# Two transformer blocks: recurrent mixer, expert retrieval, two-branch attention, feed-forward

A Trainium2 kernel in Tile, and a series of changes to it. Each change is traced through the code, then its result is given.

Activations are mostly kept feature-major as 128-partition tiles, and large products split each fp32 operand into a rounded part `hi` and a remainder `lo` that TensorE multiplies into PSUM. The retrieval layer runs `s_block` over 128 blocks of `peer_ut` while `gates` builds routing weights and `gather_dma` fetches one table row per partition; activations of blocks from `LEAD` to `NS - 1` go out to `st_d` and come back through `s_again`. The attention part has one branch with a supplied bias and one whose mask `sel` is made by `select`, with rotary embedding done in `rotate`. Tiles come from pools in which all tiles of a tag share `bufs` slots, and readers and writers of the same bytes are ordered by tracked dependencies. One stretch of the retrieval layer is scheduled by hand, in the order in which the code writes it.

## The inputs

The reference program's inputs, by name, type and shape:

~~~text
x: float32 [1, 512, 1024]
norm1_w: float32 [1, 1024]
w_in: float32 [1, 1024, 2464]
shift_mu: float32 [1, 2, 1952]
w0: float32 [1, 2, 512]
w_up: float32 [1, 2, 64, 512]
a0: float32 [1, 2, 512]
a_up: float32 [1, 2, 64, 512]
g_up: float32 [1, 160, 512]
k_k: float32 [1, 512]
k_a: float32 [1, 512]
r_k: float32 [1, 8, 64]
ln_x_w: float32 [1, 512]
ln_x_b: float32 [1, 512]
pool_w: float32 [1, 4, 128, 128]
pool_scale: float32 [1, 512]
w_out: float32 [1, 1024, 1024]
norm2_w: float32 [1, 1024]
peer_wq: float32 [1, 1024, 2048]
peer_keys: float32 [1, 8, 2, 128, 128]
peer_u: float32 [1, 16384, 1024]
peer_v: float32 [1, 16384, 1024]
norm_f_w: float32 [1024]
n1_g_2: float32 [1, 1024]
ffn1_w_in_2: float32 [1, 1024, 5632]
ffn1_w_out_2: float32 [1, 2816, 1024]
n2_g_2: float32 [1, 1024]
w_in_2: float32 [1, 1024, 4936]
rel_bias_2: float32 [1, 8, 257]
w_branch_a_2: float32 [1, 512, 1024]
w_branch_b_2: float32 [1, 512, 1024]
w_out_2: float32 [1, 1024, 1024]
n3_g_2: float32 [1, 1024]
ffn2_w_in_2: float32 [1, 1024, 5632]
ffn2_w_out_2: float32 [1, 2816, 1024]
nf_g_2: float32 [1024]
~~~

## The kernel

This version passes the check below. Parts that the changes do not touch are left out, as marked.

~~~python
import math
from contextlib import ExitStack
import concourse.bass as bass
import concourse.tile as tile
from concourse import mybir
from concourse._compat import with_exitstack
F32 = mybir.dt.float32
F32R = mybir.dt.float32r
I32 = mybir.dt.int32
U32 = mybir.dt.uint32
AF = mybir.ActivationFunctionType
ALU = mybir.AluOpType
AX = mybir.AxisListType
PSUM = bass.MemoryType.PSUM
T = 512
D = 1024
KD = 8
NH = 8
CH = 64
LAM = math.exp(-0.5)
VEC = [
    ("norm1_w", 8), ("norm2_w", 8), ("norm_f_w", 8), ("n1_g_2", 8), ("n2_g_2", 8), ("n3_g_2", 8),
# ... lines 23 to 25 left out
VOFF = {}
# ... lines 27 to 30 left out
NVEC = _o
C_BO, C_CEN, C_MX, C_ML, C_RSF, C_I2, C_E32, C_M16, C_IND = 0, 128, 256, 384, 448, 960, 1024, 1056, 1088
NCST = 1090
# ... lines 34 to 39 left out
def tile_two_blocks(ctx: ExitStack, tc: tile.TileContext, a: dict, out: bass.AP):
    nc = tc.nc
    V, S, G, PE = nc.vector, nc.scalar, nc.gpsimd, nc.tensor
    def mk(c, name, bufs, space=None, side=None):
        kw = dict(space=space) if space is not None else {}
        return c.enter_context(tc.tile_pool(name=name, bufs=bufs, side=side, reuse_waits="tile", **kw))
    const = mk(ctx, "const", 1)
    ident = const.tile([128, 128], F32, name="ident")
    vec = const.tile([128, NVEC], F32, name="vec")
    nc.sync.dma_start(vec, a["vec"])
    ones = const.tile([128, 128], F32, name="ones")
    table = const.tile([128, 1], F32, name="table")
    V.memset(ones, 1.0)
    def vv(name, j):
        o = VOFF[name] + j
        return vec[:, o:o + 1]
    def split_r(hi, lo, src, eng):
        S.activation(hi, src, AF.Copy)
        eng.tensor_sub(lo, src, hi)
    nb = mk(ctx, "nb", 2)
    def scaled_split(hi, lo, x, g, eng=None):
        S.activation(hi, x, AF.Copy, scale=g)
        (eng or V).scalar_tensor_tensor(lo, x, g, hi, op0=ALU.mult, op1=ALU.subtract)
    def add_squares(acc, pool, tag, x, k, scale=1.0, bufs=None, eng=None):
# ... lines 64 to 66 left out
        sq = pool.tile([128, D if bufs else T], F32, tag=tag, name="sq", bufs=bufs)[:, :T]
# ... lines 68 to 75 left out
    def inv_rms(ps, eps, mean=1.0 / D):
        ms = nb.tile([128, 4], F32, tag="ms", name="ms")
        V.tensor_scalar(ms, ps[:, :4], mean, eps, op0=ALU.mult, op1=ALU.add)
        S.activation(ms, ms, AF.Sqrt)
        rs = nb.tile([128, 4], F32, tag="rs", name="rs", bufs=3)
        V.reciprocal(rs, ms)
        return rs
    def spread(ps, rs, pool):
# ... lines 84 to 86 left out
        rb = pool.tile([128, T], F32, tag="rb", name="rb")
        S.activation(rb, ps, AF.Copy)
        return rb
    class Lin:
        def __init__(self, pool, w, kd, loeng=None, bufs=3, rbufs=None, part=KD, k0=0):
            self.pool, self.w, self.kd, self.loeng, self.bufs = pool, w, kd, loeng or G, bufs
            self.rbufs, self.part, self.k0 = rbufs or bufs, part, k0
            self.parts = [(k, min(part, kd - k)) for k in range(0, kd, part)]
            self.ready = {}
        def load(self, *fs):
            for p, f in [(p, f) for p in range(len(self.parts)) for f in fs]:
                k0, n = self.parts[p]
                raw = self.pool.tile([128, self.part, 128], F32, tag="wraw", name="wraw", bufs=self.rbufs)
                nc.sync.dma_start(raw[:, :n], self.w[f, :, self.k0 + k0:self.k0 + k0 + n, :])
                hi = self.pool.tile([128, self.part, 128], F32R, tag="whi", name="whi", bufs=self.bufs)
                lo = self.pool.tile([128, self.part, 128], F32R, tag="wlo", name="wlo", bufs=self.bufs)
                split_r(hi[:, :n], lo[:, :n], raw[:, :n], self.loeng)
                self.ready[f, p] = (hi, lo)
# ... lines 105 to 125 left out
    dram = ctx.enter_context(tc.tile_pool(name="dram", bufs=1, space=bass.MemoryType.DRAM))
    xdram = a["xT"].rearrange("(k p) t -> p k t", p=128)
    x1_d = dram.tile([128, KD, T], F32, name="x1_d")
    cx1 = ctx.enter_context(ExitStack())
    with ExitStack() as c1:
        pooled_d = dram.tile([4, 128, T], F32, name="pooled_d")
        gate_d = dram.tile([4, 128, T], F32, name="gate_d")
# ... lines 133 to 138 left out
        def psb(p=ppb):
            return p.tile([128, 512], F32, tag="ps", name="ps")
        cst = lw.tile([128, NCST], F32, name="cst")
        bones = cst[:, C_BO:C_BO + 128]
        ident2 = cst[:, C_I2:C_I2 + 64]
        lora = lw.tile([128, 2, T], F32, name="lora")
        mu = lw.tile([128, 16], F32, name="mu")
        V.tensor_add(mu, vec[:, VOFF["mu0"]:VOFF["mu0"] + 16], vec[:, VOFF["mu1"]:VOFF["mu1"] + 16])
        V.tensor_scalar(mu, mu, -1.0, 1.0, op0=ALU.mult, op1=ALU.add)
        oma = lw.tile([128, 4], F32, name="oma")
        V.tensor_scalar(oma, vec[:, VOFF["k_a"]:VOFF["k_a"] + 4], -1.0, 1.0, op0=ALU.mult, op1=ALU.add)
        nkk_ = lw.tile([128, 4], F32, name="nkk_")
# ... lines 151 to 155 left out
        hi = hp_.tile([128, KD, T], F32R, name="hi")
        lo = hp_.tile([128, KD, T], F32R, name="lo")
        pad = hp_.tile([128, T + 2], F32, name="pad")
# ... lines 159 to 162 left out
        with ExitStack() as c3:
            xp = mk(c3, "xp", 2)
            for k in range(KD):
                xk = xp.tile([128, T], F32, tag="xk", name="xk", bufs=4)
                nc.sync.dma_start(xk, xdram[:, k, :])
                if k == 0:
                    lin.load(*order[:2])
                    acc = xp.tile([128, T], F32, name="acc", bufs=1)
# ... lines 171 to 177 left out
        lin.mm_rows([(first_ps[n], order[n]) for n in range(2)], hi, lo)
        def shifted(ps, f, dst, m=128):
            V.tensor_mul(pad[:m, 1:T + 1], ps[:m, :], rb1[:m])
            S.activation(dst, pad[:m, 1:T + 1], AF.Copy, scale=mu[:m, f:f + 1])
            V.scalar_tensor_tensor(dst, pad[:m, 0:T], vv("mu0", f)[:m], dst, op0=ALU.mult, op1=ALU.add)
            V.scalar_tensor_tensor(dst, pad[:m, 2:T + 2], vv("mu1", f)[:m], dst, op0=ALU.mult, op1=ALU.add)
        sig = [tw.tile([m, T], F32, name=f"sig{m}") for m in (128, 32)]
        def gate():
            for i in range(4):
                gup = tw.tile([128, 2, 128], F32, tag="gup", name="gup", bufs=2)
# ... lines 188 to 192 left out
                gt = tw.tile([128, T], F32, tag="sh", name="gt", bufs=2)
                S.activation(gt, pg, AF.Copy)
                nc.sync.dma_start(gate_d[i], gt)
        def pooling(g, ps):
            p = tw.tile([128, T + 32], F32, tag="pool0", name="pool0")
# ... lines 198 to 200 left out
            q = tw.tile([128, T + 32], F32, tag="pool1", name="pool1")
            q2 = tw.tile([128, T + 32], F32, tag="pool2", name="pool2")
# ... lines 203 to 207 left out
            ic = tw.tile([128, T], F32, tag="ic", name="ic")
# ... lines 209 to 212 left out
            pw = tw.tile([128, 128], F32, tag="pw", name="pw")
# ... lines 214 to 216 left out
            pl = tw.tile([128, T], F32, tag="sh", name="pl", bufs=2)
# ... lines 218 to 220 left out
        rkv_d = dram.tile([3, 3, 128, T], F32, name="rkv_d")
        def w_in(n):
# ... lines 223 to 230 left out
            if f < 12:
                n, i = "rkv"[f // 4], f % 4
                if i == 0:
                    t = rkv[n, i] = lw.tile([128, T], F32, tag=n, name=n, bufs=3 if n == "v" else 1)
                    shifted(ps, f, t)
                else:
                    t = tw.tile([128, T], F32, tag="sh", name="sh", bufs=2)
                    shifted(ps, f, t)
                    nc.sync.dma_start(rkv_d[f // 4, i - 1], t)
            elif f == 12:
                t = tw.tile([128, T], F32, tag="sh", name="sh", bufs=2)
# ... lines 242 to 245 left out
            elif f < 16:
                m = 128 if f == 14 else 32
                t = tw.tile([128, T], F32, tag="sh", name="sh", bufs=2)
# ... lines 249 to 257 left out
        Q = {}
# ... lines 259 to 262 left out
        def c8(ap):
            return ap.rearrange("p (c t) -> p c t", t=64)
        def mm2(ps, w_, x_, start=True, stop=True):
            for j in (0, 64):
                PE.matmul(ps[j:j + 64], w_[j:j + 64], x_[j:j + 64], start=start, stop=stop, tile_position=(j, j))
        def c4(ps):
            return ps.rearrange("p (c t) -> p c t", t=128)
        mlow = cst[:, C_ML:C_ML + 64]
        mx = cst[:, C_MX:C_MX + 128]
        def head_scale(pp, sq, eps):
# ... lines 273 to 276 left out
            rs = tp.tile([128, 2, 8], F32, tag=f"rs{eps is None}", name="rs", bufs=2)
# ... lines 278 to 291 left out
        def front(i):
            pool = slots[i % 3][0]
            qd = Q[i] = {}
            if i:
                for q, n in enumerate("rkv"):
                    rkv[n, i] = lw.tile([128, T], F32, tag=n, name=n, bufs=3 if n == "v" else 1)
                    nc.sync.dma_start(rkv[n, i], rkv_d[q, i - 1])
            rT, kT, vT = rkv["r", i], rkv["k", i], rkv["v", i]
            wup = lw.tile([128, 4, 128], F32, tag="wup", name="wup", bufs=1)
            nc.sync.dma_start(wup, a["wa_up"][i])
            rbo = tp.tile([128, 128], F32, tag="rbo", name="rbo")
            G.tensor_scalar(rbo, bones, vv("r_k", i), None, op0=ALU.mult)
            sq = tp.tile([128, T], F32, tag="e2", name="sq")
            S.activation(sq, kT, AF.Square, scale=vv("k_k", i))
            nkk = tp.tile([128, T], F32, tag="nkk", name="nkk")
# ... lines 307 to 309 left out
            for d in range(2):
                for n, (tag, b) in enumerate((("sg", "w0"), ("at", "a0"))):
                    pz = psb(ppf)
                    PE.matmul(pz, wup[:, d * 2 + n, :], lora[:, n, :], start=True, stop=True)
                    t = tp.tile([128, T], F32, tag=tag, name=tag, bufs=2)
                    S.activation(t, flip(pz) if d else pz, AF.Sigmoid, bias=vv(b, d * 4 + i))
                    sga.append(t)
            gl = qd["gl"] = pool.tile([128, 2, 8, 128], F32, tag="gl", name="gl")
            rr = []
            for d in range(2):
                u = qd[d] = {}
                sg, at = sga[d * 2:d * 2 + 2]
                def fl(ap):
                    return flip(ap) if d else ap
                cs = tp.tile([128, T], F32, tag="e2", name="cs")
                V.tensor_tensor_scan(cs, cst[:, C_RSF:C_RSF + T], sg, 0.0, op0=ALU.mult, op1=ALU.add)
                en = tp.tile([128, T], F32, tag="e3", name="en")
                S.activation(en, cs, AF.Exp, scale=LAM)
                ex = tp.tile([128, 8, 65], F32, tag="e4", name="e4")
                G.memset(ex[:, :, 0:1], 1.0)
                S.activation(ex[:, :, 1:65], c8(cs), AF.Exp, scale=-LAM)
                za = tp.tile([128, 8, 64], F32, tag="za", name="za", bufs=2)
                V.tensor_mul(za, c8(fl(nkk)), ex[:, :, 0:64])
                rd = u["rd"] = pool.tile([128, 8, 128], F32, tag=f"rd{d}", name="rd")
# ... lines 334 to 336 left out
                kb = tp.tile([128, 8, 128], F32, tag="kb", name="kb")
                bt = tp.tile([128, T], F32, tag="bt", name="bt")
# ... lines 339 to 343 left out
                r_ = tp.tile([128, T], F32, tag="sg", name="r_", bufs=2)
                G.tensor_mul(r_, at, fl(rT))
                rr.append(r_)
                x_ = u["x"] = pool.tile([128, 8, 128], F32, tag=f"x{d}", name="x")
                kc = u["kc"] = pool.tile([128, 8, 128], F32, tag=f"kc{d}", name="kc")
                at_ = u["at"] = pool.tile([128, 8, 64], F32, tag=f"at{d}", name="at")
# ... lines 350 to 371 left out
            bon = qd["bon"] = tp.tile([128, T], F32, tag="bon", name="bon", bufs=3)
            V.tensor_mul(bon, pb, vT)
        def invert(i):
            qd = Q[i]
            lc = qd["gl"][:, :, :, 64:128]
            ld = inv.tile([128, 32, 32], F32, tag="ld", name="ld")
# ... lines 378 to 382 left out
            lr = inv.tile([128, 32, 32], F32, tag="lr", name="lr")
            V.transpose(lr.rearrange("p t s -> p s t"), ld.rearrange("p m s -> p s m"))
            lo16 = inv.tile([128, 16, 32], F32, tag="lo16", name="lo16")
            G.tensor_mul(lo16, ld[:, :16, :], mlo[:, None, :].to_broadcast([128, 16, 32]))
            tr = inv.tile([128, 32, 32], F32, tag="tr", name="tr")
# ... lines 388 to 397 left out
            for n in range(15):
                nt, ns = 15 - n, n + 1
                tm = inv.tile([128, 128], F32, tag="tm", name="tm")
# ... lines 401 to 403 left out
            dt = inv.tile([128, 32, 32], F32, tag="ld", name="dt")
            V.transpose(dt.rearrange("p m t -> p t m"), tr)
            dn = inv.tile([128, 32, 32], F32, tag="lr", name="dn")
            V.transpose(dn.rearrange("p m s -> p s m"), tr.rearrange("p t s -> p s t"))
            th = qd["th"] = slots[i % 3][0].tile([128, 8, 2, 64], F32, tag="th", name="th")
            G.memset(th, 0.0)
            def m3(ps):
                return ps.rearrange("p (m s) -> p m s", s=32)
            def block(q, c0):
                return th[qsl[q], :, :, c0:c0 + 32].rearrange("p c d s -> p d c s")
# ... lines 414 to 418 left out
            p1 = inv.tile([128, 16, 32], F32, tag="lo16", name="p1")
# ... lines 420 to 427 left out
            tn = inv.tile([128, 2, 16, 32], F32, tag="tr", name="tn")
# ... lines 429 to 450 left out
        def solve(i):
# ... lines 452 to 455 left out
            vf = tp.tile([128, T], F32, tag="vf", name="vf")
# ... lines 457 to 487 left out
        def chain(i):
# ... lines 489 to 499 left out
            pzs = ppz.tile([128, 2, 2, 64], F32, tag="pz", name="pzs")
# ... lines 501 to 508 left out
        def back(i):
            qd = Q.pop(i)
            po = qd["po"]
            gt = tp.tile([128, T], F32, tag="gt", name="gt")
            nc.sync.dma_start(gt, gate_d[i])
            o = yt[i] = yb.tile([128, T], F32, tag="y", name="y") if i < 3 else tp.tile([128, T], F32, tag="nkk", name="y")
# ... lines 515 to 518 left out
            sq = tp.tile([128, T], F32, tag="vf", name="sq")
# ... lines 520 to 558 left out
        xt = xp.tile([128, KD, T], F32, name="xt")
        for k in range(0, KD, 2):
            nc.sync.dma_start(xt[:, k:k + 2, :], xdram[:, k:k + 2, :])
        wp = mk(c1, "wp3", 1)
        def split2(k, src, xh, xl, eng):
            split_r(xh[:, k, :], xl[:, k, :], src, eng)
        def project(k0, n, xh, xl, done=False):
            lin = Lin(wp, a["w_out"], n, bufs=3, part=4, k0=k0)
            for f in range(KD):
# ... lines 568 to 573 left out
        def operand():
            return [wp.tile([128, 4, T], F32R, tag=n, name=n) for n in ("ph", "pl")]
        ph, pl = operand()
        for k in range(4):
            t = wp.tile([128, T], F32, tag="pd", name="pd")
# ... lines 579 to 590 left out
        hu = xu.tile([128, KD, T], F32R, name="hu")
        lu = xu.tile([128, KD, T], F32R, name="lu")
        sums = wp.tile([128, T], F32, name="sums")
# ... lines 594 to 597 left out
    st_d = dram.tile([NS - LEAD, 128, ND], F32, name="st_d")
    gates_d = dram.tile([ND // TS, 128, 128, TS], F32, name="gates_d")
    hb = mk(ctx, "hb", 1)
    hi = hb.tile([128, KD, T], F32R, name="hi")
    lo = hb.tile([128, KD, T], F32R, name="lo")
    wb = mk(ctx, "wb", 3)
    def blin(w, kd, loeng=None):
        return Lin(wb, w, kd, loeng, bufs=3, rbufs=3)
    with ExitStack() as c1:
        pk = mk(c1, "pk", 1)
        pss = mk(c1, "pss", 2, PSUM)
        htok = pk.tile([128, D], F32, name="htok")
        acc = pk.tile([128, D], F32, name="acc")
        idx = pk.tile([128, 128], I32, name="idx")
        gw = pk.tile([128, 128], F32, name="gw")
        act = pk.tile([128, 128], F32, name="act")
        coef = pk.tile([128, 128], F32, name="coef")
        fence = pk.tile([128, 1], F32, name="fence")
        G.memset(acc, 0.0)
        held = {}
        uld = {}
        seq = list(range(LEAD, NS)) + list(range(LEAD)) + list(range(NS, 128))
        place = {b: n for n, b in enumerate(seq)}
        rows = {}
        def u_load(b):
            raw = wb.tile([128, KD, 128], F32, tag="wraw", name="uraw", bufs=3)
            nc.sync.dma_start(raw, a["peer_ut"][b])
            uh = wb.tile([128, KD, 128], F32R, tag="whi", name="uh")
            ul = wb.tile([128, KD, 128], F32R, tag="wlo", name="ul")
            split_r(uh, ul, raw, V)
            uld[b] = (uh, ul)
        def s_block(b):
            if b not in uld:
                u_load(b)
            uh, ul = uld.pop(b)
            n = place[b] + 1
            if n < 128 and seq[n] not in uld:
                u_load(seq[n])
            ps = pss.tile([128, ND], F32, tag="pss", name="pss")
            n = 0
            for w_, x_ in ((uh, lo), (ul, hi), (uh, hi)):
                for k in range(KD):
                    PE.matmul(ps, w_[:, k, :], x_[:, k, :ND], start=n == 0, stop=n == 23)
                    n += 1
            st = pk.tile([128, ND], F32, tag="st" if b < LEAD or b >= NS else "sp", name="st",
                         bufs=LEAD + 2 if b < LEAD or b >= NS else 2)
            S.activation(st, ps, AF.Gelu)
            if LEAD <= b < NS:
                nc.sync.dma_start(st_d[b - LEAD], st)
            else:
                held[b] = st
        def s_again(b):
            st = held[b] = pk.tile([128, ND], F32, tag="st", name="st", bufs=LEAD + 2)
            nc.sync.dma_start(st, st_d[b - LEAD])
        def gather_dma(s, pool):
            if s >= 256:
                return
            tab, i = (a["peer_u"], s) if s < 128 else (a["peer_v"], s - 128)
            r = rows[s] = pool.tile([128, D], F32, tag="row", name="row", bufs=8 if s >= U1 else 5)
            G.indirect_dma_start(out=r, out_offset=None, in_=tab,
                                 in_offset=bass.IndirectOffsetOnAxis(ap=idx[:, i:i + 1], axis=0))
        def gather(s):
            r = rows.pop(s)
            if s < 128:
                V.scalar_tensor_tensor(r, r, 1.0, htok, op0=ALU.mult, op1=ALU.mult, accum_out=act[:, s:s + 1])
                if s == 127:
                    S.activation(coef, act, AF.Gelu)
                    V.tensor_mul(coef, coef, gw)
            else:
                V.scalar_tensor_tensor(acc, r, coef[:, s - 128:s - 127], acc, op0=ALU.mult, op1=ALU.add)
        with ExitStack() as c2:
            hp_ = mk(c2, "hp4", 1)
            pps = mk(c2, "pps4", 2, PSUM)
            ppt = mk(c2, "ppt4", 2, PSUM)
            ppg = mk(c2, "ppg4", 2, PSUM)
            io = hp_.tile([128, 128], F32, name="io")
            G.iota(io, pattern=[[1, 128]], base=0, channel_multiplier=0, allow_small_or_imprecise_dtypes=True)
            vals = hp_.tile([128, 4, 8, 2, 16], F32, name="vals")
            ids = hp_.tile([128, 4, 8, 2, 16], U32, name="ids")
            def top16(v_, i_, s_):
# ... lines 678 to 680 left out
                s2 = tp.tile([128, 128], F32, tag="mr", name="mr")
# ... lines 682 to 684 left out
            with ExitStack() as c3:
                tp = mk(c3, "tp4q", 2)
                np_ = mk(c3, "np4", 3)
                keys = np_.tile([128, 16, 128], F32, name="keys", bufs=1)
                nc.sync.dma_start(keys, a["keys"])
# ... lines 690 to 692 left out
                def normed(k):
                    h = np_.tile([128, T], F32, tag="h", name="h")
                    V.scalar_tensor_tensor(h, xt[:, k, :], vv("norm2_w", k), rb2, op0=ALU.mult, op1=ALU.mult)
                    split_r(hi[:, k, :], lo[:, k, :], h, G)
                    pt = ppt.tile([128, 512], F32, tag="pt", name="pt")
                    PE.transpose(pt[:, :128], h[:, ND:], ident)
                    S.activation(htok[:, k * 128:(k + 1) * 128], pt[:, :128], AF.Copy)
                first_ps = [pps.tile([128, 512], F32, tag="ps", name="ps") for n in range(2)]
                lin.mm_rows([(first_ps[f], f) for f in range(2)], hu, lu)
                for f in range(16):
                    if f < 2:
                        ps = first_ps[f]
                    else:
                        ps = pps.tile([128, 512], F32, tag="ps", name="ps")
# ... lines 707 to 709 left out
                    q = tp.tile([128, T], F32, tag="q", name="q")
                    V.tensor_mul(q, ps, rb2)
                    ps = ppt.tile([128, 512], F32, tag="pt", name="ps")
# ... lines 713 to 715 left out
                    s_ = tp.tile([128, 4, 128], F32, tag="s", name="s", bufs=2)
# ... lines 717 to 723 left out
            def route(t, out):
                v_, i_ = vals[:, t], ids[:, t]
                idf = tp.tile([128, 8, 2, 16], F32, tag="idf", name="idf", bufs=1)
                V.tensor_copy(idf, i_)
                cand = tp.tile([128, 8, 80], F32, tag="cand", name="cand", bufs=1)
                def b4(ap, n):
                    return ap[:, :, :, None].to_broadcast([128, 8, ap.shape[2], n])
                V.tensor_add(cand[:, :, 0:16], v_[:, :, 0, 0:1].to_broadcast([128, 8, 16]), v_[:, :, 1, :])
                V.tensor_add(cand[:, :, 16:72].rearrange("p h (i j) -> p h i j", j=8), b4(v_[:, :, 0, 1:8], 8),
                             v_[:, :, 1, None, 0:8].to_broadcast([128, 8, 7, 8]))
                V.tensor_add(cand[:, :, 72:80], v_[:, :, 0, 8:16], v_[:, :, 1, 0:1].to_broadcast([128, 8, 8]))
                yield
                top = tp.tile([128, 8, 16], F32, tag="top", name="top", bufs=1)
                pos = tp.tile([128, 8, 16], U32, tag="pos", name="pos", bufs=1)
                for h in range(8):
                    top16(top[:, h], pos[:, h], cand[:, h])
                    yield
                ab = tp.tile([128, 2, 8, 16], U32, tag="ab", name="ab", bufs=1)
                V.tensor_scalar(ab[:, 0], pos, 3, None, op0=ALU.logical_shift_right)
                V.tensor_scalar(ab[:, 1], pos, 7, None, op0=ALU.bitwise_and)
                abf = tp.tile([128, 2, 8, 16], F32, tag="abf", name="abf", bufs=1)
                V.tensor_copy(abf, ab)
                ij = tp.tile([128, 2, 8, 16], F32, tag="ij", name="ij", bufs=1)
                late = tp.tile([128, 8, 16], F32, tag="late", name="late", bufs=1)
                V.tensor_scalar(late, abf[:, 0], 9.0, None, op0=ALU.is_equal)
                V.tensor_mul(late, late, abf[:, 1])
                V.tensor_sub(ij[:, 1], abf[:, 1], late)
                V.tensor_scalar(ij[:, 0], abf[:, 0], -1.0, 0.0, op0=ALU.add, op1=ALU.max)
                V.tensor_add(ij[:, 0], ij[:, 0], late)
                V.tensor_scalar(late, abf[:, 0], 1.0, 8.0, op0=ALU.is_equal, op1=ALU.mult)
                V.tensor_add(ij[:, 1], ij[:, 1], late)
                gt = tp.tile([128, 8, 16], F32, tag="gt", name="gt", bufs=1)
                V.tensor_sub(gt, top, top[:, :, 0:1].to_broadcast([128, 8, 16]))
                S.activation(gt, gt, AF.Exp)
                yield
                e12 = tp.tile([128, 2, 8, 16], F32, tag="e12", name="e12", bufs=1)
                for p in range(2):
                    for hh in range(2):
                        hs_ = slice(hh * 4, hh * 4 + 4)
                        oh = tp.tile([128, 4, 16, 16], F32, tag="oh", name="oh", bufs=2)
                        V.tensor_tensor(oh, ij[:, p, hs_, :, None].to_broadcast([128, 4, 16, 16]),
                                        io[:, None, None, 0:16].to_broadcast([128, 4, 16, 16]), op=ALU.is_equal)
                        V.tensor_mul(oh, oh, idf[:, hs_, p, None, :].to_broadcast([128, 4, 16, 16]))
                        V.tensor_reduce(e12[:, p, hs_], oh, axis=AX.X, op=ALU.add)
                        yield
                sm = tp.tile([128, 2, 8], F32, tag="sm", name="sm", bufs=1)
                V.tensor_reduce(sm[:, 0], gt, axis=AX.X, op=ALU.add)
                V.reciprocal(sm[:, 1], sm[:, 0])
                rb_ = sm[:, 1, :, None].to_broadcast([128, 8, 16])
                if t == NT_:
                    V.tensor_mul(gw.rearrange("p (h s) -> p h s", s=16), gt, rb_)
                    e_ = e12.rearrange("p q h s -> p q (h s)")
                    V.scalar_tensor_tensor(idx, e_[:, 0], 128.0, e_[:, 1], op0=ALU.mult, op1=ALU.add)
                    return
                V.tensor_mul(gt, gt, rb_)
                pt = ppt.tile([128, 512], F32, tag="pt", name="pt")
                for n, src in enumerate((e12[:, 0], e12[:, 1], gt)):
                    PE.transpose(pt[:, n * 128:(n + 1) * 128], src.rearrange("p h s -> p (h s)"), ident)
                tr = out[t] = tp.tile([128, 3, 128], F32, tag="gtr", name="gtr", bufs=2)
                S.activation(tr.rearrange("p a t -> p (a t)"), pt[:, :384], AF.Copy)
            done_ = [0, 0]
            def fill(n):
                for _ in range(n):
                    if done_[0] < NS - HOLD:
                        s_block(seq[done_[0]])
                        done_[0] += 1
            def row_u():
                n = done_[1]
                if n < U1:
                    if n + 4 < U1:
                        gather_dma(n + 4, rp)
                    gather(n)
                    done_[1] += 1
            def gates(t, tr, other):
                for hf in range(128 // TS):
                    stg = tp.tile([128, 128, TS], F32, tag="stg", name="stg", bufs=2)
                    for q in range(TS // 8):
                        t0 = hf * TS + q * 8
                        oo = [tp.tile([128, 8, 128], F32, tag=f"o{n}", name=f"o{n}") for n in range(2)]
                        for n in (1, 0):
                            V.tensor_tensor(oo[n], io[:, None, :].to_broadcast([128, 8, 128]),
                                            tr[:, n, t0:t0 + 8, None].to_broadcast([128, 8, 128]), op=ALU.is_equal)
                        for i in range(8):
                            S.activation(oo[0][:, i, :], oo[0][:, i, :], AF.Copy, scale=tr[:, 2, t0 + i:t0 + i + 1])
                        for e in (0, 4):
                            pg = ppg.tile([128, 4, 128], F32, tag="pg", name="pg")
                            for i in range(4):
                                PE.matmul(pg[:, i, :], oo[1][:, e + i, :], oo[0][:, e + i, :], start=True, stop=True)
                            S.activation(stg[:, :, q * 8 + e:q * 8 + e + 4], pg.rearrange("p t i -> p i t"), AF.Copy)
                        fill(1)
                        row_u()
                        if t == NT_ - 1 and q % 2:
                            row_u()
                        if t == NT_ - 1 and hf == 128 // TS - 1 and q >= 2:
                            for n in seq[done_[0]:done_[0] + q]:
                                if n not in uld:
                                    u_load(n)
                        next(other, None)
                    nc.sync.dma_start(gates_d[t * (128 // TS) + hf], stg)
                for _ in other:
                    pass
            rp = mk(c2, "rp4", 1)
            trs = {}
            for n, _ in enumerate(route(NT_, trs)):
                if n % 2:
                    fill(1)
            for s in range(4):
                gather_dma(s, rp)
            for n, _ in enumerate(route(0, trs)):
                fill(1)
            for t in range(NT_):
                gates(t, trs.pop(t), route(t + 1, trs) if t + 1 < NT_ else iter(()))
            fill(NS - HOLD - done_[0])
            while done_[1] < U1:
# ... lines 838 to 840 left out
        xt = xbig.tile([128, KD, T], F32, name="xt")
        with ExitStack() as c2:
# ... lines 843 to 845 left out
            pv = [psv.tile([128, 512], F32, name=f"pv{n}") for n in range(6)]
            vld, gld, sp = {}, {}, {}
            def v_dma(b, gates=True):
                raw = vp_.tile([128, D], F32, tag="vraw", name="vraw", bufs=3)
                nc.sync.dma_start(raw, a["peer_v"][b * 128:(b + 1) * 128, :])
                vld[b] = raw
                if b % 4 == 0 and gates:
                    v_gate(b)
            def v_gate(b):
                gt = vp_.tile([128, ND // TS, 4, TS], F32, tag="gate", name="gate")
                nc.sync.dma_start(gt, gates_d[:, :, b:b + 4, :].rearrange("g p b t -> p g b t"))
                for i in range(4):
                    gld[b + i] = gt[:, :, i, :]
            def v_hi(b):
                vh = vp_.tile([128, D], F32R, tag="vh", name="vh")
                S.activation(vh, vld[b], AF.Copy)
                vld[b] = (vld[b], vh)
            def v_lo(b):
                raw, vh = vld[b]
                vl = vp_.tile([128, D], F32R, tag="vl", name="vl")
                V.tensor_sub(vl, raw, vh)
                vld[b] = (vh, vl)
            def g_mul(b):
                st = held[b]
                V.tensor_mul(st.rearrange("p (g t) -> p g t", t=TS), st.rearrange("p (g t) -> p g t", t=TS), gld.pop(b))
            def g_split(b):
                st = held.pop(b)
                gh = gp.tile([128, ND], F32R, tag="gh", name="gh")
                gl = gp.tile([128, ND], F32R, tag="gl", name="gl")
                split_r(gh, gl, st, V)
                sp[b] = (gh, gl)
            by_hand = c2.enter_context(ExitStack())
            by_hand.enter_context(tc.manual_schedule())
            cost = [1 if b + LEAD < NS or b + LEAD >= 128 else 3 for b in range(128)]
            def gs(b):
                return U1 + (256 - U1) * sum(cost[:b]) // sum(cost)
            for n in range(NS - HOLD, NS):
                if n < NS - 2 and seq[n + 2] not in uld:
                    u_load(seq[n + 2])
                s_block(seq[n])
                if n == NS - HOLD:
                    v_dma(0, False)
                if n == NS - HOLD + 2:
                    v_gate(0)
                    v_dma(1, False)
                if n == NS - 4:
                    G.tensor_copy(fence, held[seq[n]][:, 0:1])
                    for s in range(gs(0), gs(1)):
                        gather_dma(s, gp)
                if n == NS - 3:
                    g_mul(0)
                    g_split(0)
                    v_hi(0)
                    v_lo(0)
            for b in range(128):
                n = b + 1
                if b + 2 < 128:
                    v_dma(b + 2)
                for s in range(gs(b + 1), gs(b + 2)):
                    gather_dma(s, gp)
                if n < 128:
# ... lines 907 to 927 left out
            tok = [gp.tile([128, D], F32, tag="row", name="tok", bufs=8) for _ in range(NT_)]
# ... lines 929 to 931 left out
            gc = gp.tile([128, KD], F32, name="gc", bufs=1)
            of, og = VOFF["norm_f_w"], VOFF["n1_g_2"]
            V.tensor_mul(gc, vec[:, of:of + KD], vec[:, og:og + KD])
            acc1 = gp.tile([128, D], F32, tag="row", name="acc1", bufs=8)[:, :T]
            acc2 = gp.tile([128, D], F32, tag="row", name="acc2", bufs=8)[:, :T]
            for k in range(KD):
                pt = pss.tile([128, 512], F32, tag="pss", name="pt")
# ... lines 939 to 945 left out
            r1 = inv_rms(total(pss.tile([128, 512], F32, tag="pss", name="pn"), acc1), 1e-5)
            r2 = gp.tile([128, 4], F32, name="r2", bufs=1)
            V.tensor_mul(r2, r1, r1)
            V.tensor_mul(r2, r2, total(pss.tile([128, 512], F32, tag="pss", name="pn"), acc2)[:, :4])
            r2 = inv_rms(r2, 1e-6)
            V.tensor_mul(r2, r2, r1)
            rbf = spread(pss.tile([128, 512], F32, tag="pss", name="pn"), r1, nx)
            rb = spread(pss.tile([128, 512], F32, tag="pss", name="pn"), r2, nx)
# ... lines 954 to 956 left out
    def follow(ppn, sqp, gname):
        acc = sqp.tile([128, T], F32, tag="acc", name="acc", bufs=1)
        def feed(k):
# ... lines 960 to 962 left out
            if k == KD - 1:
                last = sqp.tile([128, T], F32, tag="sq", name="last")
# ... lines 965 to 971 left out
            if last is not None:
                ps = total(ppn.tile([128, 512], F32, tag="ps", name="ps"), acc, last)
                feed.rs = inv_rms(ps, 1e-6)
                feed.ps = ppn.tile([128, 512], F32, tag="ps", name="ps")
                feed.rb = spread(feed.ps, feed.rs, nx)
        return feed
    def ffn(wi, wo, rb, gname, first=None, last=False):
        with ExitStack() as c2:
# ... lines 980 to 983 left out
            dh = hp_.tile([128, 22, T], F32R, name="dh")
            dl = hp_.tile([128, 22, T], F32R, name="dl")
# ... lines 986 to 990 left out
            first_ps = [pps.tile([128, 512], F32, tag="ps", name="ps") for n in range(3)]
            lin.mm_rows(list(zip(first_ps, order)), hi, lo)
            def product(n):
                if n < 3:
                    ps = first_ps[n]
                else:
                    ps = pps.tile([128, 512], F32, tag="ps", name="ps")
# ... lines 998 to 1001 left out
            for f in range(22):
                pg = product(2 * f)
                pu = product(2 * f + 1)
                sg = tp.tile([128, T], F32, tag="sg", name="sg")
                V.tensor_mul(sg, pg, rb)
                S.activation(sg, sg, AF.Silu)
                up = tp.tile([128, T], F32, tag="up", name="up")
# ... lines 1009 to 1014 left out
            for f in range(KD):
                ps = pps.tile([128, 512], F32, tag="ps", name="ps")
# ... lines 1017 to 1029 left out
    with ExitStack() as c1:
# ... lines 1031 to 1034 left out
        oh_ = hp_.tile([128, 8, T], F32R, name="oh_")
        ol_ = hp_.tile([128, 8, T], F32R, name="ol_")
        qka = hp_.tile([128, 4, 2, T], F32, name="qka")
        qki = hp_.tile([128, 5, T], F32, name="qki")
        va = hp_.tile([128, 4, T], F32, name="va")
        ga = [qka[:, f // 2, f % 2, :] for f in range(KD)]
        gb = [qki[:, f, :] for f in range(5)] + [va[:, f, :] for f in range(3)]
        def mm(lin_, f, xh, xl, pool=ppl, m=128):
            ps = pool.tile([128, 512], F32, tag="ps", name="ps")
            lin_.mm(ps[:m], f, xh, xl, m)
            return ps
        with ExitStack() as c2:
            qp = mk(c2, "qp", 1)
            qb = qp.tile([128, 4, T], F32, name="qb")
            kb = qp.tile([128, T], F32, name="kb")
            vb = qp.tile([128, 4, 128], F32, name="vb")
            wi = qp.tile([128, 4, 8], F32, name="wi")
            tp = mk(c2, "tpa", 2)
            pps = mk(c2, "ppsa", 2, PSUM)
            ppt = mk(c2, "ppta", 2, PSUM)
            ppo = mk(c2, "ppoa", 1, PSUM)
            ppi = mk(c2, "ppia", 1, PSUM)
            lin.load(0)
            rope = qp.tile([128, 2, T], F32, name="rope")
            nc.sync.dma_start(rope, a["rope"])
            rperm = qp.tile([128, 128], F32, name="rperm")
            nc.sync.dma_start(rperm, a["rperm"])
            sel = qp.tile([128, 3, T], F32, name="sel")
            quad = qp.tile([128, 128], F32, name="quad")
            V.memset(quad, 0.0)
            V.memset(quad[0:64, 64:128], -1.0e30)
            def rows(f, dst, m=128):
                ps = mm(lin, f, hi, lo, m=m)
                if f + 1 < 39:
                    lin.load(f + 1)
                V.tensor_mul(dst, ps[:m], n2.rb[:m])
            def rotate(src, dst, m=128):
                pr = ppt.tile([128, 512], F32, tag="pt", name="pr")
                PE.matmul(pr[:m], rperm[:m, :m], src, start=True, stop=True)
                t1 = tp.tile([128, T], F32, tag="r", name="t1", bufs=3)
                G.tensor_mul(t1[:m], src, rope[:m, 0, :])
                t2 = tp.tile([128, T], F32, tag="r", name="t2", bufs=3)
                V.tensor_mul(t2[:m], pr[:m], rope[:m, 1, :])
                V.tensor_add(dst, t1[:m], t2[:m])
            def roped(f, dst):
                rows(f, dst)
                rotate(dst, dst)
            def tokens(f, dst):
                fm = tp.tile([128, T], F32, tag="r", name="fm", bufs=3)
                rows(f, fm)
                pt = ppt.tile([128, 512], F32, tag="pt", name="pt")
                for t in range(4):
                    PE.transpose(pt[:, t * 128:(t + 1) * 128], fm[:, t * 128:(t + 1) * 128], ident)
                S.activation(dst, pt.rearrange("p (t m) -> p t m", m=128), AF.Copy)
            def select(qt):
                n = (qt + 1) * 128
                ts_ = slice(qt * 128, (qt + 1) * 128)
                sc = tp.tile([128, T], F32, tag="isc", name="isc", bufs=1)
                for h in range(8):
                    js = slice((h % 2) * 64, (h % 2) * 64 + 64)
                    ps = ppi.tile([128, 512], F32, tag="ps", name="ps")
                    PE.matmul(ps[:, :n], qki[js, h // 2, ts_], qki[js, 4, :n], start=True, stop=True)
                    r = tp.tile([128, T], F32, tag="r", name="r", bufs=3)
                    S.activation(r[:, :n], ps[:, :n], AF.Relu, scale=0.125)
                    if h == 0:
                        V.tensor_scalar(sc[:, :n], r[:, :n], wi[:, qt, 0:1], None, op0=ALU.mult)
                    else:
                        V.scalar_tensor_tensor(sc[:, :n], r[:, :n], wi[:, qt, h:h + 1], sc[:, :n],
                                               op0=ALU.mult, op1=ALU.add)
                V.memset(sc[0:64, n - 64:n], -1.0e30)
                for _ in range(16):
                    m8 = tp.tile([128, 8], F32, tag="m8", name="m8")
                    V.max(m8, sc[:, :n])
                    V.match_replace(sc[:, :n], m8, sc[:, :n], -3.0e38)
                V.tensor_scalar(sel[:, qt - 1, :n], sc[:, :n], -2.0e38, -1.0e30, op0=ALU.is_gt, op1=ALU.mult)
            def attend(br, i, qt, bias=None):
                n = (qt + 1) * 128
                ts_ = slice(qt * 128, (qt + 1) * 128)
                js = [slice(j * 64, j * 64 + 64) for j in range(2)]
                po = ppo.tile([128, 128], F32, tag="po", name="po")
                ps = [pps.tile([128, 512], F32, tag="ps", name="ps") for j in range(2)]
                for c in range(0, n, 256):
                    cs = slice(c, min(c + 256, n))
                    for j in range(2):
                        q_, k_ = (qka[js[j], i, 0, ts_], qka[js[j], i, 1, cs]) if br == 0 else \
                            (qb[js[j], i, ts_], kb[js[j], cs])
                        PE.matmul(ps[j][:, cs], q_, k_, start=True, stop=True)
                sm = tp.tile([128, 4, 2], F32, tag="sm", name="sm", bufs=4)
                p = [tp.tile([128, T], F32, tag="p", name="p", bufs=3) for j in range(2)]
                for j in range(2):
                    bs = bias[:, j, T - n:T] if br == 0 else sel[:, qt - 1, :n] if qt else quad
                    V.scalar_tensor_tensor(p[j][:, :n], ps[j][:, :n], 0.125, bs, op0=ALU.mult, op1=ALU.add)
                    V.tensor_reduce(sm[:, 0, j:j + 1], p[j][:, :n], axis=AX.X, op=ALU.max)
                V.tensor_scalar(sm[:, 1], sm[:, 0], -1.0, None, op0=ALU.mult)
                for j in range(2):
                    S.activation(p[j][:, :n], p[j][:, :n], AF.Exp, bias=sm[:, 1, j:j + 1], accum_out=sm[:, 2, j:j + 1])
                V.reciprocal(sm[:, 3], sm[:, 2])
                pn = []
                for j in range(2):
                    V.tensor_scalar(p[j][:, :n], p[j][:, :n], sm[:, 3, j:j + 1], None, op0=ALU.mult)
                    pt = ppt.tile([128, 512], F32, tag="pt", name="pt")
                    for kt in range(qt + 1):
                        ks = slice(kt * 128, (kt + 1) * 128)
                        PE.transpose(pt[:, ks], p[j][:, ks], ident)
                    t = tp.tile([128, T], F32, tag="pn", name="pn", bufs=3)
                    S.activation(t[:, :n], pt[:, :n], AF.Copy)
                    pn.append(t)
                for kt in range(qt + 1):
                    for j in range(2):
                        v_, v0 = (va, (2 * i + j) * 64) if br == 0 else (vb, j * 64)
                        PE.matmul(po[js[j], :], v_[:, kt, v0:v0 + 64], pn[j][:, kt * 128:(kt + 1) * 128],
                                  start=kt == 0, stop=kt == qt)
                split_r(oh_[:, br * 4 + i, ts_], ol_[:, br * 4 + i, ts_], po, V)
            for f in range(4):
                roped(f, qki[:, f, :])
            fm = tp.tile([128, T], F32, tag="r", name="fm", bufs=3)
            rows(4, fm)
            rotate(fm[:64], qki[:64, 4, :], 64)
            nc.sync.dma_start(qki[64:, 4, :], qki[:64, 4, :])
            pt = ppt.tile([128, 512], F32, tag="pt", name="pt")
            for t in range(4):
                PE.transpose(pt[:, t * 128:(t + 1) * 128], fm[:, t * 128:(t + 1) * 128], ident)
            S.activation(wi, pt.rearrange("p (t m) -> p t m", m=128)[:, :, 64:72], AF.Copy, scale=8 ** -0.5)
            for i in range(4):
                bias = tp.tile([128, 2, T], F32, tag="bias", name="bias")
                nc.sync.dma_start(bias, a["bias"][:, 2 * i:2 * i + 2, :])
                rows(5 + 3 * i, qka[:, i, 0, :])
                rows(6 + 3 * i, qka[:, i, 1, :])
                tokens(7 + 3 * i, va[:, :, i * 128:(i + 1) * 128])
                for qt in range(4):
                    attend(0, i, qt, bias)
                if i < 3:
                    select(i + 1)
            roped(17, kb)
            tokens(18, vb)
            def others():
                for f in range(8):
                    rows(23 + f, ga[f])
                    yield
                S.activation(qka[:, 0:2], qka[:, 0:2], AF.Sigmoid)
                S.activation(qka[:, 2:4], qka[:, 2:4], AF.Sigmoid)
                for f in range(8):
                    rows(31 + f, gb[f])
                    yield
                    V.tensor_mul(ga[f], ga[f], mm(la, f, oh_[:, 0:4, :], ol_[:, 0:4, :]))
            beside = others()
            for i in range(4):
                roped(19 + i, qb[:, i, :])
                for qt in range(4):
                    attend(1, i, qt)
                    next(beside, None)
            for _ in beside:
                pass
        with ExitStack() as c2:
            mp = mk(c2, "mp", 1)
            tp = mk(c2, "tpg", 2)
            ppn = mk(c2, "ppnm", 2, PSUM)
            pps = mk(c2, "ppsg", 4, PSUM)
            mh = mp.tile([128, KD, T], F32R, name="mh")
            ml = mp.tile([128, KD, T], F32R, name="ml")
# ... lines 1195 to 1197 left out
            for f in range(KD):
                pb = mm(lb, f, oh_[:, 4:8, :], ol_[:, 4:8, :], pps)
                sg = tp.tile([128, T], F32, tag="sg", name="sg")
# ... lines 1201 to 1204 left out
            first_ps = [pps.tile([128, 512], F32, tag="ps", name="ps") for f in range(2)]
# ... lines 1206 to 1211 left out
def _layout(inputs):
# ... lines 1213 to 1284 left out
    o["bias"] = bias
    inv_freq = np.power(np.float32(500000.0), -np.arange(0, 16, 2, dtype=np.float32) / 16).astype(np.float32)
    ang = (t.astype(np.float32)[:, None] * inv_freq[None]).astype(np.float32)
    rope = np.zeros((128, 2, T), np.float32)
    rope[:, 0] = 1.0
    rperm = np.zeros((128, 128), np.float32)
    for b in (0, 64):
        for i in range(8):
            rope[b + i, 0] = rope[b + 8 + i, 0] = np.cos(ang[:, i])
            rope[b + i, 1] = rope[b + 8 + i, 1] = np.sin(ang[:, i])
            rperm[b + 8 + i, b + i] = -1.0
            rperm[b + i, b + 8 + i] = 1.0
    o["rope"] = rope
    o["rperm"] = rperm
    return o
def kernel(**inputs):
    import numpy as _np
    import concourse.bacc as _bacc
    import concourse.tile as _tile
    from concourse import mybir as _mybir
    from concourse.bass_utils import run_bass_kernel_spmd as _run
    nc = _bacc.Bacc("TRN2", target_bir_lowering=False, num_devices=1)
    arrays = _layout(inputs)
    aps = {n: nc.dram_tensor(n, v.shape, _mybir.dt.from_np(v.dtype), kind="ExternalInput").ap()
           for n, v in arrays.items()}
    out = nc.dram_tensor("out", (D, T), F32, kind="ExternalOutput").ap()
    with _tile.TileContext(nc) as tc:
        tile_two_blocks(tc, aps, out)
    r = _run(nc, [arrays], core_ids=[0])
    return _np.ascontiguousarray(r.results[0]["out"].T)[None]
~~~

## The check

Each version is built for the chip and then run in the instruction-level simulator with its race detector on. The run must end, and the outputs must be finite and agree with the reference within bounds. A version can fail by a data race (a PSUM bank conflict among them), a semaphore race, a deadlock, NaN or inf, wrong values, a read of memory that it has not written, or a refusal by the build. The simulator fills memory that was never written with NaN and refuses most reads of bytes that still belong to an earlier tile. Tile gives a tile its slot at its first write; tiles of one tag take their slots in the order in which the code first writes them, while other ready work may be reordered; a deadlock over slots is found when the kernel is built.

## Change 1, to the kernel above

~~~diff
--- before.py
+++ after.py
@@ -1057,8 +1057,6 @@
             lin.load(0)
             rope = qp.tile([128, 2, T], F32, name="rope")
             nc.sync.dma_start(rope, a["rope"])
-            rperm = qp.tile([128, 128], F32, name="rperm")
-            nc.sync.dma_start(rperm, a["rperm"])
             sel = qp.tile([128, 3, T], F32, name="sel")
             quad = qp.tile([128, 128], F32, name="quad")
             V.memset(quad, 0.0)
@@ -1069,13 +1067,15 @@
                     lin.load(f + 1)
                 V.tensor_mul(dst, ps[:m], n2.rb[:m])
             def rotate(src, dst, m=128):
-                pr = ppt.tile([128, 512], F32, tag="pt", name="pr")
-                PE.matmul(pr[:m], rperm[:m, :m], src, start=True, stop=True)
+                pr = tp.tile([128, T], F32, tag="r", name="pr", bufs=3)
+                G.memset(pr[:m], 0.0)
+                for b in range(0, m, 64):
+                    nc.sync.dma_start(pr[b:b + 8], src[b + 8:b + 16])
+                    nc.sync.dma_start(pr[b + 8:b + 16], src[b:b + 8])
                 t1 = tp.tile([128, T], F32, tag="r", name="t1", bufs=3)
                 G.tensor_mul(t1[:m], src, rope[:m, 0, :])
-                t2 = tp.tile([128, T], F32, tag="r", name="t2", bufs=3)
-                V.tensor_mul(t2[:m], pr[:m], rope[:m, 1, :])
-                V.tensor_add(dst, t1[:m], t2[:m])
+                V.tensor_mul(pr[:m], pr[:m], rope[:m, 1, :])
+                V.tensor_add(dst, t1[:m], pr[:m])
             def roped(f, dst):
                 rows(f, dst)
                 rotate(dst, dst)
@@ -1287,15 +1287,12 @@
     ang = (t.astype(np.float32)[:, None] * inv_freq[None]).astype(np.float32)
     rope = np.zeros((128, 2, T), np.float32)
     rope[:, 0] = 1.0
-    rperm = np.zeros((128, 128), np.float32)
     for b in (0, 64):
         for i in range(8):
             rope[b + i, 0] = rope[b + 8 + i, 0] = np.cos(ang[:, i])
-            rope[b + i, 1] = rope[b + 8 + i, 1] = np.sin(ang[:, i])
-            rperm[b + 8 + i, b + i] = -1.0
-            rperm[b + i, b + 8 + i] = 1.0
+            rope[b + 8 + i, 1] = np.sin(ang[:, i])
+            rope[b + i, 1] = -rope[b + 8 + i, 1]
     o["rope"] = rope
-    o["rperm"] = rperm
     return o
 def kernel(**inputs):
     import numpy as _np
~~~

The change makes `rotate` build `pr` with a memset and row-swapping DMAs instead of a matmul by `rperm`, and moves the signs into the second plane of `rope`. Two things are to be checked: whether three slots of tag `r` suffice for `fm`, `pr` and `t1` when live together, and whether `pr` times `rope[:m, 1, :]` equals the earlier signed product on every row.

`fm` is written by `rows(4, fm)` and read by four `PE.transpose` calls after `rotate(fm[:64], qki[:64, 4, :], 64)`, so it lives across that call. Inside, `pr` gets its slot at `G.memset(pr[:m], 0.0)` and `t1` at `G.tensor_mul`; `t2` is gone. That is three tiles for `bufs=3`. `pr` and `t1` both end at `V.tensor_add(dst, t1[:m], pr[:m])`, before `tokens` writes the next tile of the tag, so no fourth slot is needed.

The row copies overwrite bytes of the memset and feed the multiply, so shared bytes order memset, copies and multiply. Where `src` is `dst`, the final add waits for the copies that read it.

For `m=64` only `b = 0` runs; otherwise 0 and 64. Row `b + i` of `pr` holds `src[b + 8 + i]` and meets minus sine; row `b + 8 + i` holds `src[b + i]` and meets plus sine. The removed `rperm` put -1.0 and 1.0 on exactly these pairs and the sine had a plus sign on both. On all other rows the memset's zero meets a zero from `np.zeros`.

Verdict: it passes the check.

Result: the version passed the check.

## Change 2, to the kernel above

~~~diff
--- before.py
+++ after.py
@@ -1052,8 +1052,7 @@
             tp = mk(c2, "tpa", 2)
             pps = mk(c2, "ppsa", 2, PSUM)
             ppt = mk(c2, "ppta", 2, PSUM)
-            ppo = mk(c2, "ppoa", 1, PSUM)
-            ppi = mk(c2, "ppia", 1, PSUM)
+            ppo = mk(c2, "ppoa", 2, PSUM)
             lin.load(0)
             rope = qp.tile([128, 2, T], F32, name="rope")
             nc.sync.dma_start(rope, a["rope"])
@@ -1090,22 +1089,28 @@
                 n = (qt + 1) * 128
                 ts_ = slice(qt * 128, (qt + 1) * 128)
                 sc = tp.tile([128, T], F32, tag="isc", name="isc", bufs=1)
-                for h in range(8):
-                    js = slice((h % 2) * 64, (h % 2) * 64 + 64)
-                    ps = ppi.tile([128, 512], F32, tag="ps", name="ps")
-                    PE.matmul(ps[:, :n], qki[js, h // 2, ts_], qki[js, 4, :n], start=True, stop=True)
-                    r = tp.tile([128, T], F32, tag="r", name="r", bufs=3)
-                    S.activation(r[:, :n], ps[:, :n], AF.Relu, scale=0.125)
-                    if h == 0:
-                        V.tensor_scalar(sc[:, :n], r[:, :n], wi[:, qt, 0:1], None, op0=ALU.mult)
-                    else:
-                        V.scalar_tensor_tensor(sc[:, :n], r[:, :n], wi[:, qt, h:h + 1], sc[:, :n],
-                                               op0=ALU.mult, op1=ALU.add)
+                for i in range(4):
+                    ps = [pps.tile([128, 512], F32, tag="ps", name="ps") for j in range(2)]
+                    for j in range(2):
+                        js = slice(j * 64, j * 64 + 64)
+                        PE.matmul(ps[j][:, :n], qki[js, i, ts_], qki[js, 4, :n], start=True, stop=True)
+                    for j in range(2):
+                        h = 2 * i + j
+                        r = tp.tile([128, T], F32, tag="r", name="r", bufs=3)
+                        S.activation(r[:, :n], ps[j][:, :n], AF.Relu, scale=0.125)
+                        if h == 0:
+                            V.tensor_scalar(sc[:, :n], r[:, :n], wi[:, qt, 0:1], None, op0=ALU.mult)
+                        else:
+                            V.scalar_tensor_tensor(sc[:, :n], r[:, :n], wi[:, qt, h:h + 1], sc[:, :n],
+                                                   op0=ALU.mult, op1=ALU.add)
+                    yield
                 V.memset(sc[0:64, n - 64:n], -1.0e30)
-                for _ in range(16):
+                for k in range(16):
                     m8 = tp.tile([128, 8], F32, tag="m8", name="m8")
                     V.max(m8, sc[:, :n])
                     V.match_replace(sc[:, :n], m8, sc[:, :n], -3.0e38)
+                    if k % 2:
+                        yield
                 V.tensor_scalar(sel[:, qt - 1, :n], sc[:, :n], -2.0e38, -1.0e30, op0=ALU.is_gt, op1=ALU.mult)
             def attend(br, i, qt, bias=None):
                 n = (qt + 1) * 128
@@ -1155,6 +1160,7 @@
             for t in range(4):
                 PE.transpose(pt[:, t * 128:(t + 1) * 128], fm[:, t * 128:(t + 1) * 128], ident)
             S.activation(wi, pt.rearrange("p (t m) -> p t m", m=128)[:, :, 64:72], AF.Copy, scale=8 ** -0.5)
+            keys = (None for qt in (1, 2) for _ in select(qt))
             for i in range(4):
                 bias = tp.tile([128, 2, T], F32, tag="bias", name="bias")
                 nc.sync.dma_start(bias, a["bias"][:, 2 * i:2 * i + 2, :])
@@ -1163,8 +1169,9 @@
                 tokens(7 + 3 * i, va[:, :, i * 128:(i + 1) * 128])
                 for qt in range(4):
                     attend(0, i, qt, bias)
-                if i < 3:
-                    select(i + 1)
+                    if i:
+                        for _ in range(2):
+                            next(keys, None)
             roped(17, kb)
             tokens(18, vb)
             def others():
@@ -1180,9 +1187,17 @@
             beside = others()
             for i in range(4):
                 roped(19 + i, qb[:, i, :])
-                for qt in range(4):
+            for _ in keys:
+                pass
+            keys = select(3)
+            for qt in range(4):
+                if qt == 3:
+                    for _ in keys:
+                        pass
+                for i in range(4):
                     attend(1, i, qt)
                     next(beside, None)
+                    next(keys, None)
             for _ in beside:
                 pass
         with ExitStack() as c2:
~~~

The change turns `select` into a generator stepped between `attend` calls, gives its scores `pps` tiles, doubles `ppo` in place of `ppi`, and loops the second branch by `qt` outermost. Two things are to be checked: whether `select(3)` issues its reads of `qki` before `others` overwrites it through `gb`, and whether each `sel[:, qt - 1]` is written before `attend(1, i, qt)` reads it.

`select` yields after each of four score pairs and after every odd `k` of 16, which makes 12 yields. All its reads of `qki` lie before the fourth. `keys = select(3)` gets one `next` per `attend`, so those reads are issued by the fourth call, at `qt = 0`. `others` spends its first eight steps on `ga`, which is `qka`; `gb[0]`, the first piece of `qki` to be overwritten, comes in step nine, at `qt = 2`. The reads are ahead of the writes.

In the first branch, three values of `i` times four `qt` times two give 24 calls. Call 13 passes the end of `select(1)` and writes `sel[:, 0]`. Call 24 stops at the last yield of `select(2)`; the loop `for _ in keys: pass` resumes it and writes `sel[:, 1]` before any `attend(1, i, qt)`. `select(3)` has had 12 calls when `qt == 3` exhausts it, which writes `sel[:, 2]` just before its readers.

The PSUM pools opened here stay at six banks, two each for `pps`, `ppt` and `ppo`. Each step of `select` finishes with both `ps` tiles before it yields.

Verdict: it passes the check.

Result: the version passed the check.

## Change 3, to the kernel above

~~~diff
--- before.py
+++ after.py
@@ -785,7 +785,7 @@
             def fill(n):
                 for _ in range(n):
                     if done_[0] < NS - HOLD:
-                        s_block(seq[done_[0]])
+                        s_block(done_[0])
                         done_[0] += 1
             def row_u():
                 n = done_[1]
~~~

The change makes `fill` pass `done_[0]` itself to `s_block` in place of `seq[done_[0]]`, while the other users of `seq` and `place` stay as they are. Two things are to be checked: whether `fill` and the hand-scheduled loop together compute every block below `NS` exactly once, and whether every pair that `s_block` preloads into `uld` is consumed before its slots are needed again.

`fill` now runs blocks 0 to `NS - HOLD - 1`. The hand-scheduled loop still runs `s_block(seq[n])` for `n` from `NS - HOLD` to `NS - 1`. In `seq`, blocks `LEAD` to `NS - 1` stand first, so block `b` among them has place `b - LEAD`, and blocks 0 to `LEAD - 1` fill the places up to `NS - 1`. There are still `NS` calls, but, with `LEAD` below `NS - HOLD`, block `LEAD - 1` runs in both parts. Block `NS - HOLD` runs in neither: `fill` stops just before it, and its place `NS - HOLD - LEAD` lies below the first `n` of the loop.

Preloads still follow `place`. `s_block(NS - HOLD - 1)` loads block `NS - HOLD`, which nothing pops; its last access is `split_r`, so it holds no slot afterwards. `s_block` loads whatever is absent from `uld`, so the preloads shift when weights arrive and cannot supply a skipped block.

A block from `LEAD` to `NS - 1` reaches `held` only by way of `st_d`. For `NS - HOLD` the store into `st_d[b - LEAD]` is never issued. The load in `s_again` reads a whole slab that was never written, and the simulator has filled it with NaN.

Verdict: it produces NaN or inf.

Result: the version produced NaN or inf.

~~~text
NonfiniteError: st_d_5388 has 49152 nan elements, 100%
~~~

## Change 4, on top of change 2

~~~diff
--- before.py
+++ after.py
@@ -790,8 +790,8 @@
             def row_u():
                 n = done_[1]
                 if n < U1:
-                    if n + 4 < U1:
-                        gather_dma(n + 4, rp)
+                    if n + 2 < U1:
+                        gather_dma(n + 2, rp)
                     gather(n)
                     done_[1] += 1
             def gates(t, tr, other):
@@ -814,10 +814,6 @@
                         row_u()
                         if t == NT_ - 1 and q % 2:
                             row_u()
-                        if t == NT_ - 1 and hf == 128 // TS - 1 and q >= 2:
-                            for n in seq[done_[0]:done_[0] + q]:
-                                if n not in uld:
-                                    u_load(n)
                         next(other, None)
                     nc.sync.dma_start(gates_d[t * (128 // TS) + hf], stg)
                 for _ in other:
~~~

The change makes `row_u` call `gather_dma` two rows ahead instead of four, and drops the early `u_load` calls at the end of `gates`. Two things are to be checked: whether `rows` and the five `row` slots stay consistent with the opening loop that gathers four rows, and whether the hand-scheduled loop loads each block of `seq` it needs within three weight slots.

The opening loop still fetches rows 0 to 3. `row_u` at `n = 0` then fetches row 2 again and at `n = 1` row 3 again, and `rows[s]` now names the second copy. The second copy of row 2 is the fifth tile of the tag. The sixth, for row 3, finds row 0 already read by `gather(0)`, and the first copies of rows 2 and 3 have no reader to hold them. Both copies use the same column of `idx`, so `rows.pop(s)` returns the right data. From `n = 2` on, `n`, `n + 1` and `n + 2` are live, three of five slots.

The last `fill` leaves only `seq[NS - HOLD]` in `uld`. At the first `n`, the hand-scheduled loop calls `u_load(seq[n + 2])`, and `s_block(seq[n])` itself loads `seq[n + 1]`: three pairs. The next pass loads `seq[n + 3]` into the slots of `seq[n]`, whose 24 matmuls are already issued, and finds `seq[n + 2]` present.

Every later pass loads at most one pair, after one has been consumed. Each block is thus loaded before its matmuls, and never more than three pairs are live.

Verdict: it passes the check.

Result: the version passed the check.

## Change 5, on top of change 2

~~~diff
--- before.py
+++ after.py
@@ -1187,8 +1187,6 @@
             beside = others()
             for i in range(4):
                 roped(19 + i, qb[:, i, :])
-            for _ in keys:
-                pass
             keys = select(3)
             for qt in range(4):
                 if qt == 3:
~~~

The change removes the loop that exhausts `keys` before `keys` is bound to `select(3)`. Two things are to be checked: whether the `next(keys, None)` calls in the first branch carry `select(2)` through its final write of `sel[:, 1, :n]`, and whether the single `isc` slot passes to the `sc` of `select(3)` with no earlier use outstanding.

`select` yields four times in its score loop and eight times in its loop over `k`, at each odd value: 12 yields. The write `V.tensor_scalar(sel[:, qt - 1, :n], ...)` stands after the last of them. `keys` chains `select(1)` and `select(2)`, 24 yields in all. The first branch calls `next(keys, None)` for `i` 1 to 3, four `qt`, twice each: 24 calls. Call 13 goes past the end of `select(1)` and writes `sel[:, 0]`. Call 24 stops `select(2)` at its last yield, `k = 15`, one statement short of its write. `keys = select(3)` then drops that generator, and `sel[:, 1]` is never written.

The `isc` slot is clear. The last traced use of the `sc` of `select(2)` is its sixteenth `V.match_replace`, and `select(3)` writes its own `sc` only when stepped later.

At `qt = 1`, `attend` reads `sel[:, 0, :256]`, which exists. At `qt = 2`, `i = 0`, its `V.scalar_tensor_tensor` takes `sel[:, 1, :384]` as `bs`. Those bytes of `sel` have had no write of their own and still belong to a tile that used the space earlier, so the read is refused.

Verdict: it reads memory that it has not written, or goes out of bounds.

Result: the version read memory that it had not written, or went out of bounds.

~~~text
RuntimeError: Attempt to read data for sbuf tensor sel_20104 (id: 2845) accessed memory that's potentially conflicting with
  - dl_17763 (line 985, id: 2571)
~~~

## Change 6, to the kernel above

~~~diff
--- before.py
+++ after.py
@@ -1106,6 +1106,8 @@
                     m8 = tp.tile([128, 8], F32, tag="m8", name="m8")
                     V.max(m8, sc[:, :n])
                     V.match_replace(sc[:, :n], m8, sc[:, :n], -3.0e38)
+                    if k % 2:
+                        yield
                 V.tensor_scalar(sel[:, qt - 1, :n], sc[:, :n], -2.0e38, -1.0e30, op0=ALU.is_gt, op1=ALU.mult)
             def attend(br, i, qt, bias=None):
                 n = (qt + 1) * 128
@@ -1155,6 +1157,7 @@
             for t in range(4):
                 PE.transpose(pt[:, t * 128:(t + 1) * 128], fm[:, t * 128:(t + 1) * 128], ident)
             S.activation(wi, pt.rearrange("p (t m) -> p t m", m=128)[:, :, 64:72], AF.Copy, scale=8 ** -0.5)
+            keys = (None for qt in (1, 2) for _ in select(qt))
             for i in range(4):
                 bias = tp.tile([128, 2, T], F32, tag="bias", name="bias")
                 nc.sync.dma_start(bias, a["bias"][:, 2 * i:2 * i + 2, :])
@@ -1163,8 +1166,9 @@
                 tokens(7 + 3 * i, va[:, :, i * 128:(i + 1) * 128])
                 for qt in range(4):
                     attend(0, i, qt, bias)
-                if i < 3:
-                    select(i + 1)
+                    if i:
+                        for _ in range(2):
+                            next(keys, None)
             roped(17, kb)
             tokens(18, vb)
             def others():
@@ -1180,9 +1184,17 @@
             beside = others()
             for i in range(4):
                 roped(19 + i, qb[:, i, :])
-                for qt in range(4):
+            for _ in keys:
+                pass
+            keys = select(3)
+            for qt in range(4):
+                if qt == 3:
+                    for _ in keys:
+                        pass
+                for i in range(4):
                     attend(1, i, qt)
                     next(beside, None)
+                    next(keys, None)
             for _ in beside:
                 pass
         with ExitStack() as c2:
~~~

The change adds a conditional `yield` on `k` to the loop of `select`, steps the resulting generator between `attend` calls, and loops the second branch by `qt` outermost. Two things are to be checked: whether `k` has a value in `select`, whose loop variable is `_`, and whether each `sel[:, qt - 1]` is complete before `attend(1, i, qt)` reads it.

`select` assigns no `k`, so the name comes from `tile_two_blocks`, whose body binds it in loops such as `for k in range(KD):` before `select` first runs. The test `k % 2` is therefore defined, and it is the same for all 16 passes of one selection. An odd `k` yields 16 times per call of `select`; an even one never yields. In both cases the statement makes `select` a generator.

With 16 yields, the 24 `next` calls of the first branch finish `select(1)` at call 17, which writes `sel[:, 0]`, and leave `select(2)` at its eighth yield. `for _ in keys: pass` then writes `sel[:, 1]`. With none, the first call runs both selections whole. Either way both slices precede the second branch. `select(3)` gets at most 12 calls before `if qt == 3:` exhausts it, so `sel[:, 2]` is written before its readers.

No yield stands in the score loop, so all eight reads of `qki` fall in the first step of `select(3)`, at `qt = 0`. `others` first overwrites `qki` in its ninth step, at `qt = 2`. Each `sc` ends before the next selection writes the single `isc` slot.

Verdict: it passes the check.

Result: the version passed the check.

## Change 7, on top of change 1

~~~diff
--- before.py
+++ after.py
@@ -1287,12 +1287,15 @@
     ang = (t.astype(np.float32)[:, None] * inv_freq[None]).astype(np.float32)
     rope = np.zeros((128, 2, T), np.float32)
     rope[:, 0] = 1.0
+    rperm = np.zeros((128, 128), np.float32)
     for b in (0, 64):
         for i in range(8):
             rope[b + i, 0] = rope[b + 8 + i, 0] = np.cos(ang[:, i])
-            rope[b + 8 + i, 1] = np.sin(ang[:, i])
-            rope[b + i, 1] = -rope[b + 8 + i, 1]
+            rope[b + i, 1] = rope[b + 8 + i, 1] = np.sin(ang[:, i])
+            rperm[b + 8 + i, b + i] = -1.0
+            rperm[b + i, b + 8 + i] = 1.0
     o["rope"] = rope
+    o["rperm"] = rperm
     return o
 def kernel(**inputs):
     import numpy as _np
~~~

The change makes `_layout` fill both halves of the second plane of `rope` with the plain sine again and emit `rperm` again, leaving `rotate` as it is. Two things are to be checked: whether `pr` times `rope[:m, 1, :]` carries the sign that the rotation needs on rows `b` to `b + 7`, and whether the input `rperm` may be declared without a reader.

`rotate` copies `src[b + 8:b + 16]` into rows `b` to `b + 7` of `pr` and `src[b:b + 8]` into rows `b + 8` to `b + 15`. Copies carry no sign, so it can come only from `rope[:m, 1, :]`. `_layout` now stores plus sine on both halves. Row `b + i` of `dst` becomes `src[b + i]` times cosine plus `src[b + 8 + i]` times sine, where a rotation subtracts the second term. The -1.0 in `rperm[b + 8 + i, b + i]` states that sign, but `rotate` does not use `rperm`. Rows `b + 8` to `b + 15` are right.

`kernel` declares one input for every entry of `arrays`, so `rperm` becomes a DRAM tensor that no instruction touches. That is harmless.

The pair map is now cosine and sine in a symmetric matrix, not a rotation. A query and a key at the same angle θ gain a cross term of sin 2θ in their product. It enters `qki`, `qb` and `kb`, hence the choice in `select` and the softmax of `attend(1, i, qt)`. Everything stays finite and ordered, but the second branch attends with wrong scores and the output values are wrong.

Verdict: it gives wrong values.

Result: the version gave wrong values.

~~~text
output 0 (1, 512, 1024): relative error 4.007e-01 (under 2e-2 is asked for); farthest at (0, 321, 245): -0.878416121006012 for 5.652085304260254
~~~
